# A change to a kernel

A Trainium2 kernel in raw Bass. Each change is traced through the code before it is run; then its result is given, and at the end why.

## The inputs

From the reference program:

~~~python
D_MODEL = 1024
BATCH = 1
SEQ = 512
DEPTH = 1
D_MIX = D_MODEL
HEAD_DIM = 64
RWKV_WIDTH = D_MIX // 2
SB_WIDTH = D_MIX - RWKV_WIDTH
RWKV_HEADS = RWKV_WIDTH // HEAD_DIM
SB_HEADS = SB_WIDTH // HEAD_DIM
DECAY_LORA = 64
ICLR_LORA = 64
SHIFT_COLS = 3 * RWKV_WIDTH + DECAY_LORA + ICLR_LORA
RWKV_COLS = SHIFT_COLS + RWKV_WIDTH
SB_COLS = 4 * SB_WIDTH
IN_COLS = RWKV_COLS + SB_COLS
Q_BLOCK = 128
NORM_EPS = 1e-6
GN_EPS = 64e-5
N_MIXERS = 4
CHUNK = 64
CONV_K = 5
PLE_DIM = 256
GDN_QK_HEADS = 8
GDN_V_HEADS = 16
GDN_HEAD_DIM = 128
GDN_KEY_WIDTH = GDN_QK_HEADS * GDN_HEAD_DIM
GDN_VAL_WIDTH = GDN_V_HEADS * GDN_HEAD_DIM
GDN_CONV_CH = 2 * GDN_KEY_WIDTH + GDN_VAL_WIDTH
GDN_IN = GDN_CONV_CH + GDN_VAL_WIDTH + 4 * GDN_V_HEADS
M2_D_INNER = 2 * D_MODEL
M2_HEAD_DIM = 64
M2_HEADS = M2_D_INNER // M2_HEAD_DIM
M2_GROUPS = 4
M2_HEADS_PER_GROUP = M2_HEADS // M2_GROUPS
M2_STATE = 128
M2_CONV_CH = M2_D_INNER + 2 * M2_GROUPS * M2_STATE
HG_EXPAND = 128
GLA_HEADS = 4
def setup_inputs(seed=0):
    out = dict(first_inputs(seed))
    for name, value in second_inputs(seed + 1).items():
        if name != "x":
            out[name + "_2"] = value
    return out
def setup_inputs(seed=0):
    import zlib
    import numpy as np
    out = dict(_drawn_inputs(seed))
    spreads = {}
    factors = {'decay_w2': 3.48,
     'k_k': 6.434,
     'k_a': 4.229,
     'rwkv_ln_w': 4.797,
     'rwkv_ln_b': 7.968,
     'sb_norm_g': 4.571,
     'gdn_norm_w_2': 5.218,
     'moe_b_group_2': 140.477,
     'moe_b_router_2': 18.805}
    for name, (base, spread) in spreads.items():
        noise = np.random.default_rng([zlib.crc32(name.encode()), seed]).standard_normal(out[name].shape)
        drawn = base * np.exp(spread * noise) if base else spread * noise
        out[name] = jnp.asarray(drawn.astype(out[name].dtype))
    for name, factor in factors.items():
        out[name] = (out[name] * factor).astype(out[name].dtype)
    return out
~~~

## The kernel

This version passes the check below. Parts that the changes do not touch are left out, as marked.

~~~python
from contextlib import ExitStack
import math
import numpy as np
import concourse.bass as bass
from concourse import mybir
F32 = mybir.dt.float32
BF16 = mybir.dt.bfloat16
U8 = mybir.dt.uint8
U32 = mybir.dt.uint32
I32 = mybir.dt.int32
ALU = mybir.AluOpType
ACT = mybir.ActivationFunctionType
X_AXIS = mybir.AxisListType.X
P = 128
SEQ, D = 512, 1024
NT = SEQ // P
ND = D // P
HD = 64
QB = 32
# ... lines 20 to 31 left out
LEVELS = 7
# ... lines 33 to 40 left out
    def step(self, name=None):
        self.k += 1
        if name is not None:
            self.names[name] = self.k
        n, self.owed = 1 + self.owed, 0
        return self.sem, self.unit * n
# ... lines 47 to 57 left out
    def at(self, name, i=None):
        if "steps" in self.names or "per iteration" in self.names:
            return self.sem, self.value(self.names[name], i)
        return self.sem, self.value(self.names.get(name, 1), i)
# ... lines 62 to 77 left out
def repeat(ap, n):
    return ap.unsqueeze(1).to_broadcast([ap.shape[0], n, ap.shape[1]])
def build(nc, a, out, book):
    ctx = ExitStack()
    def sb(name, shape, dt=F32):
# ... lines 83 to 91 left out
    ident = sb("ident", [P, P])
# ... lines 93 to 98 left out
    quad = sb("quad", [P, LEVELS - 1, 4, HD], U8)
# ... lines 100 to 108 left out
    ps = ctx.enter_context(nc.psum_tensor("ps", [P, 8, 512], F32))
    FIXED, FSLOTS = 4, P // 2
# ... lines 111 to 183 left out
        for name, at, n in PARAMS:
# ... lines 185 to 211 left out
    def _(pool):
# ... lines 213 to 215 left out
        def keep(out_, in_, pattern, op, base, mult):
            link(pool.affine_select(out=out_, in_=in_, pattern=pattern, compare_op=op, fill=0.0, base=base,
                                    channel_multiplier=mult))
# ... lines 219 to 221 left out
        pool.nop().then_inc(*su_pool.step("ident"))
# ... lines 223 to 236 left out
        for lv in range(LEVELS - 1):
# ... lines 238 to 259 left out
    def _(pe):
        pe.wait_ge(*su_pool.at("ident"))
        pe.wait_ge(c_in, 16)
        pe.transpose(ps[:, 1, 0:ND], crow[0:ND, :], ident[0:ND, 0:ND]).then_inc(*su_pe.step("c column"))
# ... lines 264 to 351 left out
    tok = take(NT, 3, P)
# ... lines 353 to 358 left out
    U = take(P)
    bonus = take(SEQ)
    maskQ = take(4, P)
    N_ = take(2, NT, P)
    TT_ = take(2, NT, P)
    Tc = take(2, NT, HD)
    TTc = take(2, NT, HD)
    Vc = take(2, NT, HD)
    HALF = (slice(0, HD), slice(HD, P))
    QUARTER = [slice(r * QB, r * QB + QB) for r in range(4)]
    WID = [SEQ - j * P for j in range(NT)]
    OFF = (0, 512, 1024, 896)
# ... lines 371 to 388 left out
    Q = yT[:, ND:2 * ND, :].rearrange("p k n -> p (k n)").rearrange("p (h c j t) -> p h c j t", h=2, c=NT, j=4)
    lo_pe, lo_dve, lo_act, lo_pool = steps("lora_products"), steps("lora_vector"), steps("lora_scalar"), steps("lora_pool")
    rw_pe, rw_dve, rw_act, rw_pool = steps("rwkv_products"), steps("rwkv_vector"), steps("rwkv_scalar"), steps("rwkv_pool")
# ... lines 392 to 404 left out
    def mixed_part(pe, bank, lo, hi):
        t, h, mm = bank // 2, bank % 2, None
        for i in range(lo, hi):
            k = MIX[i]
            mm = pe.matmul(ps[:, bank, :], yT[:, k, t * P:(t + 1) * P], wo1(k)[:, 512 * h:512 * h + 512], start=(i == 0), stop=(i == ND - 1))
        return mm
# ... lines 411 to 415 left out
    def _(sp):
# ... lines 417 to 428 left out
        def body(n, last):
# ... lines 430 to 436 left out
            if last:
# ... lines 438 to 442 left out
                sp.wait_ge(*rw_pe.at("sb O", n))
# ... lines 444 to 457 left out
    def _(pe):
# ... lines 459 to 480 left out
        KEPT = ["sb q", "sb k", "raw 0", "raw 1"]
        def next_products(n, lo, hi):
            for s in range(lo, hi):
                i, k = s // ND, s % ND
                w, j, name = NEXT[i]
                if k == 0 and i >= 2:
                    pe.wait_ge(*rw_act.at(KEPT[i - 2], n))
# ... lines 488 to 495 stand in the diff
            pe.wait_ge(*lo_act.end())
            pe.wait_ge(*lo_dve.end())
            pe.wait_ge(*lo_pool.end())
            pe.wait_ge(*rw_act.at("sb k", n - 1))
            for j in range(NT):
                for h in range(2):
                    r = slice(h * HD, h * HD + HD)
# ... lines 503 to 508 left out
            pe.wait_ge(*rw_act.at("raw 3", n - 1))
            pe.wait_ge(*rw2_in.at("in", n))
            for j in range(2):
                r = slice(j * HD, j * HD + HD)
# ... lines 513 to 547 left out
            for c in range(NT):
                cs = slice(c * P, c * P + P)
                if c == 1:
                    pe.wait_ge(*rw_dve.at("bonus", n))
                if c >= 2:
                    pe.wait_ge(*rw_act.at(f"tok {c - 2}", n))
                for j, src in enumerate((BK[:, 0, cs], BK[:, 1, cs], rkv[:, 2, cs])):
                    mm = pe.transpose(ps[:, 7 - c % 2, j * P:(j + 1) * P], src, ident[:])
                mm.then_inc(*rw_pe.step(f"tok {c}"))
            pe.wait_ge(*rw_act.at("sb weights 1", n))
            for c in range(NT):
                cs = slice(c * P, c * P + P)
                if c >= 2:
                    pe.wait_ge(*rw_dve.at(f"Q 1 {c - 2}", n))
                for part in range(2):
                    for h in range(2):
                        r = slice(h * HD, h * HD + HD)
                        ar = AR[r, c, :, :].rearrange("p j t -> p (j t)")
                        mm = pe.matmul(ps[:, 2 * (c % 2) + h, 256 * part:256 * part + 256], BK[r, part, cs], ar, start=True, stop=True)
                        if part:
                            mm.then_inc(*rw_pe.step(f"Q {h} {c}"))
                for h in range(2):
                    r = slice(h * HD, h * HD + HD)
# ... lines 571 to 583 stand in the diff
                    next_products(n, lo, hi)
# ... lines 585 to 592 stand in the diff
                    for h in range(2):
                        r = slice(h * HD, h * HD + HD)
# ... lines 595 to 659 stand in the diff
                    pe.wait_ge(*rw_act.at(f"RU {c - 1}", n))
                for h in range(2):
                    r = slice(h * HD, h * HD + HD)
                    mm = pe.matmul(ps[:, 0, r], Q[:, h, c, 2, :], tok[:, c, 2, r], start=(h == 0), stop=(c == 0 and h == 1), skip_group_check=True)
                if c:
# ... lines 665 to 673 left out
                for h in range(2):
                    r = slice(h * HD, h * HD + HD)
                    mm = pe.matmul(ps[:, 1, r], TT_[:, h, c, :], RU[:, r], start=True, stop=True)
                mm.then_inc(*rw_pe.step(f"U {c}"))
                fill(c, 1)
                if c < NT - 1:
                    pe.matmul(ps[:, 2, 0:P], tok[:, c, 1, :], tok[:, c, 2, :], start=True, stop=False)
                pe.wait_ge(*rw_act.at(f"U {c}", n))
                if c < NT - 1:
                    pe.matmul(ps[:, 2, 0:P], tok[:, c, 0, :], U, start=False, stop=True).then_inc(*rw_pe.step(f"S1 {c}"))
                fill(c, 2)
                for part in range(2):
                    for h in range(2):
                        r = slice(h * HD, h * HD + HD)
                        of = tok[:, c, 2, r] if part else U[:, r]
# ... lines 689 to 710 left out
    def _(act):
# ... lines 712 to 715 left out
        S = lo_act
# ... lines 717 to 723 left out
        for j in range(4):
            act.wait_ge(*lo_pe.at(f"proj {j}"))
            act.activation(mixraw[:, j, 1:SEQ + 1] if j < 3 else gpair, ps[:, FIRST[j], :], ACT.Copy).then_inc(*lo_act.step())
        QSCALE = (HD ** -0.5, 1.0)
        for j in range(2):
            act.wait_ge(*lo_pe.at(f"sb {j}"))
            act.activation(qk[:, j, :], ps[:, 5 + j, :], ACT.Copy, scale=QSCALE[j]).then_inc(*lo_act.step())
        lo_act.close()
        act.wait_ge(*lo_pool.end())
        S = rw_act
        rw_act.credit(act)
        def body(n, last):
# ... lines 736 to 753 left out
            act.activation(graw, ps[:, 7, :], ACT.Copy).then_inc(*rw_act.step("sb g"))
# ... lines 755 to 768 left out
            act.activation(vtok.rearrange("p t c -> p (t c)"), ps[:, 7, :], ACT.Copy).then_inc(*rw_act.step("sb v"))
            weights(1)
            for c in range(NT):
                act.wait_ge(*rw_pe.at(f"tok {c}", n))
                act.activation(tok[:, c, :, :].rearrange("p j t -> p (j t)"), ps[:, 7 - c % 2, 0:3 * P], ACT.Copy)\
                   .then_inc(*rw_act.step(f"tok {c}"))
# ... lines 775 to 778 left out
            for h in range(2):
                act.wait_ge(*rw_pe.at(f"A {h}", n))
                act.activation(N_[:, h, :, :].rearrange("p c t -> p (c t)"), ps[:, 4 + h, :], ACT.Copy)\
                   .then_inc(*rw_act.step(f"N {h}"))
            for lv in range(1, LEVELS):
# ... lines 784 to 794 stand in the diff
                    act.activation(osb, ps[:, 7, :], ACT.Copy).then_inc(*rw_act.step("sb O"))
                    act.activation(osq, ps[:, 7, :], ACT.Square).then_inc(*rw_act.step("sb O^2"))
            act.wait_ge(*rw_dve.at("sb sums eps", n))
            link(act.activation(osq, osq, ACT.Ln))
            act.activation(osq, osq, ACT.Exp, scale=-0.5).then_inc(*rw_act.step("sb rstd"))
            def keep(i, name):
                if last:
                    return rw_act.skip(name)
                act.wait_ge(*rw_pe.at(("sb q", "sb k", "proj 0", "proj 1", "proj 2", "projected")[i], n))
                src = ps[:, 5 + i % 2, :]
                if i < 2:
                    act.activation(qk[:, i, :], src, ACT.Copy, scale=QSCALE[i]).then_inc(*rw_act.step(name))
                elif i < 5:
# ... lines 808 to 813 stand in the diff
                act.activation(RU, ps[:, 0, 0:P], ACT.Copy).then_inc(*rw_act.step(f"RU {c}"))
                act.wait_ge(*rw_pe.at(f"U {c}", n))
# ... lines 816 to 822 stand in the diff
            act.wait_ge(*rw_dve.at("Y dev", n))
            act.activation(ysq, ysb, ACT.Square).then_inc(*rw_act.step("Y dev^2"))
            act.wait_ge(*rw_dve.at("var eps", n))
            link(act.activation(ysq, ysq, ACT.Ln))
            act.activation(ysq, ysq, ACT.Exp, scale=-0.5).then_inc(*rw_act.step("rstd"))
            keep(5, "raw 3")
# ... lines 829 to 834 left out
    def _(pool):
# ... lines 836 to 839 left out
        S = lo_pool
        link(pool.memset(TT_[HALF[1], :, :, HALF[0]], 0.0))
# ... lines 842 to 847 left out
        pool.tensor_copy(mask_by[:], ident[:]).then_inc(*lo_pool.step())
        def identity(S):
            pool.tensor_tensor(TTc.rearrange("p h c t -> p (h c) t"), repeat(identc[:], 2 * NT), repeat(ones[:, 0:HD], 2 * NT), ALU.mult)\
# ... lines 851 to 853 left out
        S = rw_pool
        rw_pool.credit(pool)
        def body(n, last):
# ... lines 857 to 863 left out
            for h in range(2):
                pool.wait_ge(*rw_dve.at(f"T {h} {LEVELS - 2}", n))
# ... lines 866 to 872 left out
    def _(dve):
# ... lines 874 to 879 left out
        S = lo_dve
# ... lines 881 to 895 left out
        S = rw_dve
        rw_dve.credit(dve)
        def body(n, last):
# ... lines 899 to 906 left out
            def softplus(h):
# ... lines 908 to 910 left out
                of = [spl[h][:, OFF[j]:OFF[j] + WID[j]] for j in range(NT)]
                link(dve.tensor_tensor(wt[:, h, 2 * P:3 * P], of[2][:, P:2 * P], of[3], ALU.add))
                dve.tensor_tensor(wt[:, h, 0:P], of[1][:, P:2 * P], of[2][:, 0:P], ALU.add).then_inc(*rw_dve.step())
                dve.tensor_tensor(wt[:, h, P:2 * P], of[1][:, 2 * P:3 * P], wt[:, h, 2 * P:3 * P], ALU.add)\
                   .then_inc(*rw_dve.step(f"sb sums {h}"))
            for j in (1, 0, 2):
                if j == 1:
                    dve.wait_ge(*lo_act.end())
                dve.wait_ge(*rw_act.at(f"raw {j}", n - 1))
# ... lines 920 to 925 left out
            dve.wait_ge(*rw_act.at("raw 3", n - 1))
# ... lines 927 to 955 left out
            for c in range(NT):
                for h in range(2):
                    dve.wait_ge(*rw_pe.at(f"Q {h} {c}", n))
                    dve.tensor_tensor(Q[:, h, c, :, :].rearrange("p j t -> p (j t)"), ps[:, 2 * (c % 2) + h, :],
                                      maskQ.rearrange("p j t -> p (j t)"), ALU.mult).then_inc(*rw_dve.step(f"Q {h} {c}"))
            dve.wait_ge(*rw_pool.at("identity", n - 1))
            dve.wait_ge(*rw_dve.last())
            for h in range(2):
                hold(dve).then_inc(*rw_dve.step())
                for q in HALF:
                    dve.copy_predicated(TTc[q, h, :, :], repeat(quad[q, 0, 0, :], NT), Q[q, h, :, 0, q]).then_inc(*rw_dve.step(f"T {h} 0"))
# ... lines 967 to 974 stand in the diff
            for lv in range(1, LEVELS):
# ... lines 976 to 986 stand in the diff
                if lv == 2:
                    dve.wait_ge(*rw_act.at("sb sigmoid", n))
                    dve.tensor_tensor(sgs, sgs, graw, ALU.mult).then_inc(*rw_dve.step())
                if lv == 5:
                    dve.wait_ge(*rw_pe.at("sb O sums", n))
                    dve.wait_ge(*rw_act.at("sb O^2", n))
                    dve.tensor_scalar(osq, ps[:, 0, :], 1.0 / HD, NORM_EPS, ALU.mult, ALU.add).then_inc(*rw_dve.step("sb sums eps"))
            for c in range(NT - 1):
                dve.wait_ge(*rw_pe.at(f"S1 {c}", n))
                for r in HALF:
                    if c == 0:
                        dve.tensor_scalar(S0[r, r], ps[r, 2, r], fac[r, 1, c:c + 1], None, ALU.mult).then_inc(*rw_dve.step("S0 1"))
                        continue
                    dve.tensor_tensor(S1[r, :], ps[r, 2, r], S0[r, r], ALU.add).then_inc(*rw_dve.step(f"S1 {c}"))
                if c:
                    dve.wait_ge(*rw_dve.at(f"S1 {c}", n))
                    for r in HALF:
# ... lines 1004 to 1032 left out
    def _(sp):
        after(sp, STICK)
        sp.dma_start(grow, flat("final_g").to_broadcast([P, D])).then_inc(o1_g, 16)
    @runs("tensor")
    def _(pe):
        def finished(t):
            for h in range(2):
                mixed_part(pe, 2 * t + h, 6, ND).then_inc(*o1_pe.step(f"y {t} {h}"))
        def turn_x(t):
            pe.wait_ge(*o1_dve.at(f"x {t}"))
            for k in range(ND):
                mm = pe.transpose(ps[:, 2 * t + k // 4, P * (k % 4):P * (k % 4) + P], xtok[:, t, k * P:(k + 1) * P], ident[:])
            mm.then_inc(*o1_pe.step(f"x^T {t}"))
        mixed_part(pe, 0, 3, 6)
        mixed_part(pe, 1, 0, 6)
        after(pe, STICK)
# ... lines 1049 to 1055 stand in the diff
        mixed_part(pe, 7, 0, 6)
        turn_x(2)
        finished(3)
        pe.wait_ge(wab_in, 16)
        for t in range(NT - 1):
            gate_columns(pe, t)
# ... lines 1062 to 1064 left out
    def _(act):
        def keep_xT(t):
            act.wait_ge(*o1_pe.at(f"x^T {t}"))
            act.activation(hT[:, :, t * P:(t + 1) * P], ps[:, 2 * t:2 * t + 2, :].rearrange("p b (k c) -> p (b k) c", k=4), ACT.Copy)\
# ... lines 1069 to 1170 left out
    def across(m):
        for e in range(2):
            to, of = QUARTER[2 * e:2 * e + 2][::1 if m % 4 < 2 else -1]
# ... lines 1174 to 1177 left out
    PLACE = {j: k for k, j in enumerate(ORDER)}
    @runs("sync")
    def _(sp):
# ... lines 1181 to 1185 left out
        sp.dma_start(alog, flat("gdn_a_log_2").to_broadcast([P, 32])).then_inc(ab_in, 16)
        sp.dma_start(dtb, flat("gdn_dt_bias_2").to_broadcast([P, 32])).then_inc(ab_in, 16)
        sp.dma_start(nw, flat("gdn_norm_w_2").to_broadcast([P, P])).then_inc(ab_in, 16)
# ... lines 1189 to 1192 left out
        for d in range(2):
            rows = gate_rows.flatten().rearrange("(a n) -> a n", a=1)[:, 48 * d * SEQ:(48 * d + 2) * SEQ]
            sp.dma_start(XD[:, 2 * d:2 * d + 2, :].rearrange("p b t -> p (b t)"), rows.to_broadcast([P, 2 * SEQ])).then_inc(gr_in.sem, 16)
# ... lines 1196 to 1200 left out
        def gate_sums_in(n):
            for d in range(2):
                at = slice((48 * d + 2 * n) * SEQ, (48 * d + 2 * n + 2) * SEQ) if isinstance(n, int) else bass.ds(n * 2 * SEQ + 48 * SEQ * d, 2 * SEQ)
                rows = gate_rows.flatten().rearrange("(a n) -> a n", a=1)[:, at]
                sp.dma_start(XD[:, 2 * d:2 * d + 2, :].rearrange("p b t -> p (b t)"), rows.to_broadcast([P, 2 * SEQ])).then_inc(*gr_in.step("in"))
# ... lines 1206 to 1223 left out
    def _(pe):
# ... lines 1225 to 1255 left out
        def z_part(s, t, ks=range(ND)):
            if t == 0 and ks[0] == 0:
                pe.wait_ge(*(gz_in.at("in", s.ago.i) if s.ago else (gz0_in, 16)))
                pe.wait_ge(*s.dve.at("norm eps 0", s.i))
                pe.wait_ge(*s.dve.at("norm eps 1", s.i))
            for k in ks:
                mm = pe.matmul(ps[:, 4 if t < 2 else 1, 256 * (t % 2):256 * (t % 2) + 256], hT[:, k, t * P:(t + 1) * P],
                               wz[:, k, :], start=(k == 0), stop=(k == ND - 1))
            if t % 2 and ks[-1] == ND - 1:
                mm.then_inc(*s.pe.step("z half" if t == 1 else "z"))
# ... lines 1266 to 1276 left out
        def solved(s, st):
            cc = blocks(st)
            if st == 0:
                pe.wait_ge(*s.ago.dve.at(f"T 1 {LEVELS - 1}", s.ago.i))
# ... lines 1281 to 1297 left out
        def attended(s, st):
            cc = blocks(st)
            pe.wait_ge(*s.act.at(f"v' {st}", s.i))
            if st:
                pe.wait_ge(*s.dve.at(f"o {st - 1}", s.i))
            if st == 1:
                pe.wait_ge(*s.dve.at("attention 2", s.i))
            for b in range(4):
                mm = pe.matmul(ps[:, 1, b * P:(b + 1) * P], attnT[:, cc[b // 2], b, :], vn[:, b, :], start=True, stop=True)
            mm.then_inc(*s.pe.step(f"o {st}"))
# ... lines 1308 to 1336 left out
        def k_tokens(s):
            pe.wait_ge(*s.act.at("z raw 0", s.i))
# ... lines 1339 to 1353 left out
        def levels(s, scan):
            for lv in range(1, LEVELS):
                top, joined = lv == LEVELS - 1, lv == LEVELS - 2
                for st in range(3):
                    if st < 2:
# ... lines 1359 to 1364 left out
                        if top:
                            for m in (0, 2, 1, 3, 4, 6, 5, 7):
                                to, of = HALF if m % 4 < 2 else HALF[::-1]
                                mm = pe.matmul(small(3 * g, m)[to, :], Nn[of, 2 * g + m // 4, m % 4, to], TTgc[of, g, m, :], start=True, stop=True)
                        elif joined:
                            for m in (0, 2, 1, 3, 4, 6, 5, 7):
                                for to, _, of, cols in across(m):
                                    mm = pe.matmul(small(3 * g, m)[to, cols], Nn[of, 2 * g + m // 4, m % 4, to], TTgc[of, g, m, cols], start=True, stop=True)
                        else:
                            for m in range(8):
                                for q in HALF:
                                    mm = pe.matmul(small(3 * g, m)[q, :], Nn[q, 2 * g + m // 4, m % 4, q], TTgc[q, g, m, :], start=True, stop=True)
                        mm.then_inc(*s.pe.step(f"V {g} {lv}"))
                        if top:
                            pe.wait_ge(*s.act.at(("k tokens", "v tokens")[g], s.i))
                            pe.nop().then_inc(admitted, 1)
                            for m in (0, 2, 1, 3, 4, 6, 5, 7):
                                q = HALF[m % 4 // 2]
                                mm = pe.matmul(small((4, 7)[g], m)[q, :], TTgc[q, g, m, :], ident[q, q], start=True, stop=True)
                            mm.then_inc(*s.pe.step(f"Tt {g} {lv}"))
                    if st == 0 and lv == 1:
                        z_part(s, 2, range(3))
# ... lines 1387 to 1397 stand in the diff
                        if not top:
                            pe.wait_ge(*s.dve.at(f"turned {g} {lv}", s.i))
                        pe.nop().then_inc(admitted, 1)
                        for m in (0, 2, 1, 3, 4, 6, 5, 7):
                            if joined:
                                for to, own, _, cols in across(m):
                                    mm = pe.matmul(small(3 * g + 2, m)[to, cols], Tgc[to, g, m, own], Vgc[to, g, m, cols], start=True, stop=True)
                            else:
                                for q in (HALF[m % 4 // 2],) if top else HALF:
# ... lines 1407 to 1412 left out
                if lv == 1:
                    z_part(s, 2, range(3, ND))
# ... lines 1415 to 1501 left out
    def _(act):
        def link(ins, S, name=None):
# ... lines 1504 to 1506 left out
        S = ab_act
# ... lines 1508 to 1517 left out
        def gate_sums():
            act.wait_ge(*ab_pe.at("rows"))
            for d in range(2):
                r = slice(32 * d, 32 * d + 32)
                act.activation(gcT[r, :], ps[r, 2 + d, :], ACT.Copy).then_inc(*S.step("rows"))
# ... lines 1523 to 1552 left out
        def keep_v(s, st):
# ... lines 1554 to 1556 left out
            act.activation(fl(vn), ps[:, 0, :], ACT.Copy).then_inc(*s.act.step(f"v' {st}"))
# ... lines 1558 to 1564 left out
        def identity(s):
            act.wait_ge(*s.dve.at("unit 0", s.i))
            act.wait_ge(*s.dve.at("unit 1", s.i))
            act.activation(Tgc.rearrange("p g m t -> p (g m) t"), repeat(identc[:], 16), ACT.Copy).then_inc(*s.act.step("identity"))
        def keep_v_tokens(s, c, d):
            act.wait_ge(*s.pe.at("v tokens", s.i))
            for b in (2 * d, 2 * d + 1):
                at = 256 * (c % 2) + P * (b % 2)
                act.activation(vtb[:, c, b, :], ps[:, 7 - c // 2, at:at + P], ACT.Copy, scale=pcg[:, 1, c, b:b + 1]).then_inc(*s.act.step("v tokens"))
        def place_T(s):
            for g in range(2):
                act.wait_ge(*s.dve.at(f"T {g} {LEVELS - 2}", s.i))
                for q in HALF:
                    act.activation(TTg[q, 2 * g:2 * g + 2, :, q].rearrange("p c b t -> p (c b) t"), TTgc[q, g, :, :], ACT.Copy).then_inc(*s.act.step("T placed"))
        def keep_z(s, half):
# ... lines 1580 to 1582 left out
            act.activation(zr[:, 2 * half:2 * half + 2, :].rearrange("p t c -> p (t c)"), ps[:, (4, 1)[half], :], ACT.Copy)\
               .then_inc(*s.act.step(f"z raw {half}"))
# ... lines 1585 to 1597 left out
        def keep_y(s, e, ago):
# ... lines 1599 to 1603 left out
            act.activation(yT[:, k, :], ps[:, 3 + e, :], ACT.Copy).then_inc(*s.act.step(f"{kind}y {e}"))
        def levels(s, scan):
# ... lines 1606 to 1608 left out
            act.activation(qkc, cv[:, 0:2, :], ACT.Copy).then_inc(*s.act.step("q k"))
            for lv in range(1, LEVELS):
                for g in range(2):
                    act.wait_ge(*s.pe.at(f"V {g} {lv}", s.i))
                    act.activation(Vgc[:, g, :, :].rearrange("p m t -> p (m t)"), ps[:, 3 * g, :], ACT.Copy).then_inc(*s.act.step(f"V {g} {lv}"))
                    if lv == LEVELS - 1:
                        act.wait_ge(*s.pe.at(f"Tt {g} {lv}", s.i))
                        act.activation(Tgc[:, g, :, :].rearrange("p m t -> p (m t)"), ps[:, (4, 7)[g], :], ACT.Copy).then_inc(*s.act.step(f"T {g} {lv}"))
# ... lines 1617 to 1624 left out
                if lv == 3:
                    act.wait_ge(*s.pe.at("k tokens", s.i))
                    act.activation(ktok.rearrange("p c t -> p (c t)"), ps[:, 4, :], ACT.Copy).then_inc(*s.act.step("k tokens"))
# ... lines 1628 to 1716 left out
    def _(dve):
        def link(ins, S, name=None):
# ... lines 1719 to 1721 left out
        S = ab_dve
# ... lines 1723 to 1767 left out
        def convolve(s, j):
            raw = ps[:, 6 + PLACE[j] % 2, :]
            dve.wait_ge(*s.act.at(f"centre {j}", s.i))
            for w in (1, 3, 0, 4):
                off = w - TAPS // 2
                to = slice(max(0, -off), SEQ - max(0, off))
                of = slice(max(0, off), SEQ - max(0, -off))
# ... lines 1775 to 1792 left out
        def triangle(s, c):
            dve.wait_ge(*s.pe.at("k k", s.i))
            dve.wait_ge(*s.act.at(f"D {c}", s.i))
            for b in range(4):
                dve.scalar_tensor_tensor(out=Nn[:, c, b, :], in0=XD[:, b, c * P:c * P + P], scalar=pcg[:, 2, c, b:b + 1],
                                         in1=ps[:, 5, c * P:(c + 1) * P], op0=ALU.mult, op1=ALU.mult).then_inc(*s.dve.step(f"N {c}"))
# ... lines 1799 to 1836 left out
        def z_clamped(s):
            for half in range(2):
                dve.wait_ge(*s.ago.act.at(f"z raw {half}", s.ago.i))
# ... lines 1840 to 1849 left out
        def z_weighted(s):
            dve.wait_ge(*s.dve.at("silu z", s.i))
            z8 = zg.rearrange("p c (e t) -> p (c e) t", e=2)
            dve.tensor_tensor(z8, z8, repeat(nw, 8), ALU.mult).then_inc(*s.dve.step("z weighted"))
# ... lines 1854 to 1870 left out
        def attention(s, c, of):
            dve.wait_ge(*of.act.at(f"D {c}", of.i))
            dve.wait_ge(*of.dve.at("qk masked", of.i))
            for d in range(2):
                dve.tensor_tensor(attnT[:, c, 2 * d:2 * d + 2, :], XD[:, 2 * d:2 * d + 2, c * P:c * P + P],
                                  repeat(qkm[:, c, d, :], 2), ALU.mult).then_inc(*s.dve.step(f"attention {c}"))
# ... lines 1877 to 1880 left out
        def put_blocks(s, g, lv):
# ... lines 1882 to 1884 left out
            if lv < LEVELS - 2:
                dve.wait_ge(*s.dve.at(f"T {g} {lv}", s.i))
                dve.transpose(Tgc[:, g, :, :].rearrange("p m t -> p (m t)"), TTgc[:, g, :, :].rearrange("p m t -> p (m t)"))\
                   .then_inc(*s.dve.step(f"turned {g} {lv + 1}"))
        k_, q_, v0, v1 = ORDER
        def first_level(s, g):
            dve.wait_ge(*s.dve.at("silu 2", s.i))
            dve.wait_ge(*s.act.at("identity", s.i))
            dve.wait_ge(*s.dve.at(f"N {2 * g + 1}", s.i))
            hold(dve).then_inc(*s.dve.step())
            for q in HALF:
                dve.copy_predicated(Tgc[q, g, :, :].rearrange("p (c b) t -> p c b t", c=2), first_block[q, :, :].unsqueeze(1).to_broadcast([HD, 2, 4, HD]),
                                    Nn[q, 2 * g:2 * g + 2, :, q]).then_inc(*s.dve.step(f"turned {g} 1"))
            dve.wait_ge(*s.dve.at(f"turned {g} 1", s.i))
            dve.transpose(TTgc[:, g, :, :].rearrange("p m t -> p (m t)"), Tgc[:, g, :, :].rearrange("p m t -> p (m t)")).then_inc(*s.dve.step(f"T {g} 0"))
        def levels(s, scan):
# ... lines 1901 to 1908 left out
            for lv in range(1, LEVELS):
                for g in range(2):
# ... lines 1911 to 1914 left out
                    for d in range(2):
                        q, b0 = HALF[d], slice(2 * d, 2 * d + 2)
                        dve.tensor_copy(TTg[q, 2 * g:2 * g + 2, b0, HALF[1 - d]], tiles4(ps[:, 3 * g + 2, :])[q, :, b0, :]).then_inc(*s.dve.step(f"T {g} {lv}"))
# ... lines 1918 to 2030 left out
    both = take(NT, NEXP)
    cnt, starts, held_by, key, pos, big, code = [take(NEXP) for _ in range(7)]
    iota = take(P)
    slot_rank, slot_fixed = take(P), take(FSLOTS)
# ... lines 2035 to 2066 left out
    o2_pe, o2_dve, o2_act, o2_pool = steps("out2_products"), steps("out2_vector"), steps("out2_scalar"), steps("out2_pool")
# ... lines 2068 to 2078 left out
    def weights(b, j, lane, of=piece):
# ... lines 2080 to 2086 left out
    def layernorm(dve, act_steps, S, t, which, name, eps, halves, parts=1):
# ... lines 2088 to 2110 left out
    def _(sp):
# ... lines 2112 to 2128 left out
        for w in range(2):
            for dst, name in ((lng, "ln_g_2"), (lnb, "ln_b_2")):
                sp.dma_start(dst[:, w, :], flat(name)[:, w * D:(w + 1) * D].to_broadcast([P, D])).then_inc(ln_in, 16)
# ... lines 2132 to 2211 left out
    def _(act):
        def keep_xT(t):
            act.wait_ge(*o2_pe.at(f"x^T {t}"))
            act.activation(hT[:, :, t * P:(t + 1) * P], ps[:, 2 * t:2 * t + 2, :].rearrange("p b (k c) -> p (b k) c", k=4), ACT.Copy)\
# ... lines 2216 to 2236 left out
        act.activation(dd, dd, ACT.Exp).then_inc(*o2_act.step("exp experts"))
        o2_act.close()
    @runs("gpsimd")
    def _(pool):
        after(pool, GDN)
# ... lines 2242 to 2252 stand in the diff
        pool.wait_ge(*o2_pool.last())
        pool.memset(held_by[:, 0:FIXED], float(FSLOTS)).then_inc(*o2_pool.step("constants"))
        pool.wait_ge(*o2_pe.at(f"h {NT - 1}"))
        pool.memset(xg, 0.0).then_inc(*o2_pool.step("token rows zeroed"))
        o2_pool.close()
# ... lines 2258 to 2267 left out
        S = of_tile("dve", i)
# ... lines 2269 to 2273 left out
        S = of_tile("dve", i)
# ... lines 2275 to 2280 left out
        S = of_tile("dve", i)
# ... lines 2282 to 2287 left out
    def _(dve):
# ... lines 2289 to 2308 left out
        dve.wait_ge(*o2_pool.at("constants"))
# ... lines 2310 to 2426 left out
        S = ex["dve"]
# ... lines 2428 to 2462 left out
        def column(dst, src, S, made=None):
# ... lines 2464 to 2479 left out
        S = ex0["pool"]
# ... lines 2481 to 2495 left out
        S = ex["pool"]
# ... lines 2497 to 2513 left out
        def projection(b, j, groups, of=piece):
# ... lines 2515 to 2531 left out
        S = ex0["pe"]
# ... lines 2533 to 2559 left out
        S = ex["pe"]
# ... lines 2561 to 2580 left out
    def _(act):
        def turned(b, S, name):
            for c in range(2):
                act.activation(xgT[:, b, 4 * c:4 * c + 4, :].rearrange("p k t -> p (k t)"), ps[:, c, :], ACT.Copy).then_inc(*S.step(name))
# ... lines 2585 to 2588 left out
        def tile(b, i):
# ... lines 2590 to 2593 left out
            act.activation(hgT[:, b, :, :].rearrange("p f t -> p (f t)"), ps[:, 4, 0:2 * P], ACT.Copy).then_inc(*S.step(f"h^T {b}"))
# ... lines 2595 to 2604 left out
        S = ex["act"]
# ... lines 2606 to 2691 left out
    def _(act):
# ... lines 2693 to 2698 left out
        act.activation(pT, ps[:, 0:2, :], ACT.Copy).then_inc(*fin_act.step("p^T"))
# ... lines 2700 to 2810 left out
~~~

## The check

Each version is built for the chip and then run in the instruction-level simulator with its race detector on. The run must end, and the outputs must be finite and agree with the reference within bounds. A version can fail by a data race, a semaphore race, a deadlock, NaN or inf, wrong values, a read of memory that it has not written, or a refusal by the build. The simulator fills memory that was never written with NaN and refuses most reads of bytes that still belong to an earlier tile.

## Change 1, to the kernel above

~~~diff
--- before.py
+++ after.py
@@ -488,8 +488,8 @@
                 mm = pe.matmul(ps[:, 5 + i % 2, :], w[:, k, j, :], hT[:, k, :], start=(k == 0), stop=(k == ND - 1))
                 if k == ND - 1:
                     mm.then_inc(*rw_pe.step(name))
-        SLOT = [0, 2, 4, 6, 8]
-        AMONG = (0, 1, 2, 2, 2, 3, 4, 5, 6)
+        AMONG = 14
+        SLOT = [14, 16, 18, 19, 21, 23, 25, 26, 28, 30, 31, 32, 34, 36, 37, 38, 40]
         rw_pe.credit(pe)
         def body(n, last):
             rw_pe.begin(n)
@@ -571,13 +571,10 @@
                     mm = pe.matmul(ps[:, 4 + h, cs], AR[r, c, 0, :], BK[r, 0, cs], start=True, stop=True)
                     if c == NT - 1:
                         mm.then_inc(*rw_pe.step(f"A {h}"))
-            pe.wait_ge(*rw_dve.at(f"Q 1 {NT - 1}", n))
-            for h in range(2):
-                pe.wait_ge(*rw_act.at(f"N {h}", n))
             def flipped(h, name):
                 q = HALF[0]
                 for c in range(NT):
-                    mm = pe.matmul(ps[q, (2, 7)[h], c * HD:(c + 1) * HD], TTc[q, h, c, :], ident[q, q], start=True, stop=True)
+                    mm = pe.matmul(crossed(h, NT + c)[q, :], TTc[q, h, c, :], ident[q, q], start=True, stop=True)
                 mm.then_inc(*rw_pe.step(name))
             def among_levels(lo, hi):
                 if not last:
@@ -585,8 +582,9 @@
                     return
                 if lo == 0:
                     pe.wait_ge(o1_in, 16 * ND)
-                mixed_part(pe, 5, AMONG[lo], AMONG[hi])
-                if hi == ND:
+                for e in range(12 * lo // AMONG, 12 * hi // AMONG):
+                    mixed_part(pe, 5 + e // 6, e % 6, e % 6 + 1)
+                if hi == AMONG:
                     rw_pe.skip(NEXT[0][2])
             def attended(js):
                 for j in js:
@@ -595,65 +593,85 @@
                         mm = pe.matmul(ps[r, 7, j * P:SEQ], vtok[:, j, r], wt[:, h, OFF[j]:OFF[j] + WID[j]], start=(j == 0),
                                        stop=(j == NT - 1))
                 return mm
+            def straight(h, k):
+                return ps[:, 1 + h, k * HD:(k + 1) * HD]
+            def crossed(h, k):
+                return ps[:, 3 + h, k * HD:(k + 1) * HD]
+            pe.wait_ge(*rw_act.at(f"tok {NT - 1}", n))
+            attended((0, 1))
             if not last:
                 pe.wait_ge(*sb_in.at("in", n))
+            pe.wait_ge(*rw_dve.at(f"Q 1 {NT - 1}", n))
+            for h in range(2):
+                pe.wait_ge(*rw_act.at(f"N {h}", n))
             among_levels(0, 2)
             for lv in range(1, LEVELS):
                 top, joined = lv == LEVELS - 1, lv == LEVELS - 2
                 for h in range(2):
                     pe.wait_ge(*rw_dve.at(f"T {h} {lv - 1}", n))
                     pe.nop().then_inc(admitted, 1)
-                    for c in range(NT):
-                        if top:
-                            mm = pe.matmul(ps[HALF[0], 1 + 3 * h, c * HD:(c + 1) * HD], N_[HALF[1], h, c, HALF[0]], TTc[HALF[1], h, c, :], start=True, stop=True)
-                        elif joined:
+                    if not top and not joined:
+                        for k in range(2):
+                            for q, o in (HALF, HALF[::-1]):
+                                pe.matmul(straight(h, k)[q, :], N_[q, h, k, q], TTc[q, h, k, :], start=True, stop=True)
+                                mm = pe.matmul(crossed(h, k)[o, :], N_[q, h, k + 2, q], TTc[q, h, k + 2, :], start=True, stop=True)
+                    else:
+                        for c in range(NT):
+                            if top:
+                                mm = pe.matmul(straight(h, c)[HALF[0], :], N_[HALF[1], h, c, HALF[0]], TTc[HALF[1], h, c, :], start=True, stop=True)
+                                continue
                             for to, of in (QUARTER[0:2], QUARTER[2:4]):
-                                mm = pe.matmul(ps[to, 1 + 3 * h, c * HD + QB:(c + 1) * HD], N_[of, h, c, to], TTc[of, h, c, QB:HD], start=True, stop=True)
-                        else:
-                            for q in HALF:
-                                mm = pe.matmul(ps[q, 1 + 3 * h, c * HD:(c + 1) * HD], N_[q, h, c, q], TTc[q, h, c, :], start=True, stop=True)
+                                mm = pe.matmul(straight(h, c)[to, QB:HD], N_[of, h, c, to], TTc[of, h, c, QB:HD], start=True, stop=True)
                     mm.then_inc(*rw_pe.step(f"V {h} {lv}"))
                     if top:
                         flipped(h, f"T {h} {lv}")
-                if lv < 3:
-                    mm = attended((0, 1) if lv == 1 else (2, 3))
-                    if lv == 2:
-                        mm.then_inc(*rw_pe.step("sb O"))
+                if lv == 1:
+                    attended((2, 3)).then_inc(*rw_pe.step("sb O"))
+                elif lv < 5:
+                    among_levels(2 * lv - 1, 2 * lv)
                 if lv == 5:
                     pe.wait_ge(*rw_act.at("sb O^2", n))
                     pe.matmul(ps[:, 0, :], pairs[:], osq, start=True, stop=True).then_inc(*rw_pe.step("sb O sums"))
+                    among_levels(9, 10)
                 if top:
-                    among_levels(6, 7)
+                    among_levels(12, 13)
                 for h in range(2):
                     pe.wait_ge(*rw_act.at(f"T {h} {lv}" if top else f"V {h} {lv}", n))
                     if not top:
                         pe.wait_ge(*rw_dve.at(f"turned {h} {lv}", n))
                     pe.nop().then_inc(admitted, 1)
-                    for c in range(NT):
-                        if joined:
+                    if not top and not joined:
+                        for k in range(2):
+                            for q, o in (HALF, HALF[::-1]):
+                                pe.matmul(straight(h, k + 2)[q, :], Tc[q, h, k, :], Vc[q, h, k, :], start=True, stop=True)
+                                mm = pe.matmul(crossed(h, k + 2)[o, :], Tc[q, h, k + 2, :], Vc[q, h, k + 2, :], start=True, stop=True)
+                    else:
+                        for c in range(NT):
+                            if top:
+                                mm = pe.matmul(crossed(h, c)[HALF[0], :], Tc[HALF[0], h, c, :], Vc[HALF[0], h, c, :], start=True, stop=True)
+                                continue
                             for to in QUARTER[::2]:
-                                mm = pe.matmul(ps[to, 3 + 3 * h, c * HD + QB:(c + 1) * HD], Tc[to, h, c, 0:QB], Vc[to, h, c, QB:HD], start=True, stop=True)
-                        else:
-                            for q in HALF[0:1] if top else HALF:
-                                mm = pe.matmul(ps[q, 3 + 3 * h, c * HD:(c + 1) * HD], Tc[q, h, c, :], Vc[q, h, c, :], start=True, stop=True)
+                                mm = pe.matmul(crossed(h, c)[to, QB:HD], Tc[to, h, c, 0:QB], Vc[to, h, c, QB:HD], start=True, stop=True)
                     mm.then_inc(*rw_pe.step(f"TT {h} {lv}"))
-                if lv in (3, 4, 5):
-                    among_levels(lv - 1 if lv < 5 else 4, lv if lv < 5 else 6)
-            among_levels(7, ND)
+                if lv < 5:
+                    among_levels(2 * lv, 2 * lv + 1)
+                if lv == 5:
+                    among_levels(10, 12)
+            among_levels(13, AMONG)
             for h in range(2):
                 pe.wait_ge(*rw_dve.at(f"T {h} {LEVELS - 1}", n))
                 pe.wait_ge(*rw_pool.at(f"TT {h}", n))
             pe.wait_ge(*rw_dve.at("sb sums eps", n))
             def fill(c, slot):
+                at = 4 * c + slot
                 if last:
-                    for s in range(ND + 8 * c + SLOT[slot], ND + 8 * c + SLOT[slot + 1]):
+                    for s in range(SLOT[at], SLOT[at + 1]):
                         if s % ND == ND - 1:
                             rw_pe.skip(NEXT[s // ND][2])
-                    at = 4 * c + slot
                     for e in range(12 * at // 16, 12 * (at + 1) // 16):
-                        mixed_part(pe, (6, 3)[e // 6], e % 6, e % 6 + 1)
+                        mixed_part(pe, 3 + e // 6, e % 6, e % 6 + 1)
                 else:
-                    next_products(n, ND + 8 * c + SLOT[slot], ND + 8 * c + SLOT[slot + 1])
+                    next_products(n, SLOT[at], SLOT[at + 1])
             for c in range(NT):
                 cs = slice(c * P, c * P + P)
                 if c:
@@ -784,11 +802,15 @@
                 for h in range(2):
                     q = HALF[0] if lv == LEVELS - 1 else slice(0, P)
                     act.wait_ge(*rw_pe.at(f"V {h} {lv}", n))
-                    act.activation(Vc[q, h, :, :].rearrange("p c t -> p (c t)"), ps[q, 1 + 3 * h, 0:NT * HD], ACT.Copy)\
-                       .then_inc(*rw_act.step(f"V {h} {lv}"))
+                    if lv < LEVELS - 2:
+                        act.activation(Vc[:, h, :, :].rearrange("p (g c) t -> p g (c t)", g=2), ps[:, 1 + h:4 + h:2, 0:P], ACT.Copy)\
+                           .then_inc(*rw_act.step(f"V {h} {lv}"))
+                    else:
+                        act.activation(Vc[q, h, :, :].rearrange("p c t -> p (c t)"), ps[q, 1 + h, 0:NT * HD], ACT.Copy)\
+                           .then_inc(*rw_act.step(f"V {h} {lv}"))
                     if lv == LEVELS - 1:
                         act.wait_ge(*rw_pe.at(f"T {h} {lv}", n))
-                        act.activation(Tc[q, h, :, :].rearrange("p c t -> p (c t)"), ps[q, (2, 7)[h], 0:NT * HD], ACT.Copy)\
+                        act.activation(Tc[q, h, :, :].rearrange("p c t -> p (c t)"), ps[q, 3 + h, 256:512], ACT.Copy)\
                            .then_inc(*rw_act.step(f"T {h} {lv}"))
                 if lv == 3:
                     act.wait_ge(*rw_pe.at("sb O", n))
@@ -808,6 +830,7 @@
                     act.activation(mixraw[:, i - 2, 1:SEQ + 1], src, ACT.Copy).then_inc(*rw_act.step(name))
                 else:
                     act.activation(gpair, src, ACT.Copy).then_inc(*rw_act.step(name))
+            keep(0, "sb q")
             act.wait_ge(*rw_dve.at("silu g", n))
             for c in range(NT):
                 act.wait_ge(*rw_pe.at(f"RU {c}", n))
@@ -816,7 +839,8 @@
                 if c:
                     act.wait_ge(*rw_pe.at(f"Y {c - 1}", n))
                 act.activation(U, ps[:, 1, 0:P], ACT.Copy).then_inc(*rw_act.step(f"U {c}"))
-                keep(c, ("sb q", "sb k", "raw 0", "raw 1")[c])
+                if c < NT - 1:
+                    keep(c + 1, ("sb k", "raw 0", "raw 1")[c])
             act.wait_ge(*rw_pe.at(f"Y {NT - 1}", n))
             act.activation(ysb, ps[:, 7, :], ACT.Copy).then_inc(*rw_act.step("Y"))
             keep(4, "raw 2")
@@ -967,8 +991,13 @@
             def turned(lv):
                 for h in range(2):
                     dve.wait_ge(*rw_dve.at(f"T {h} {lv - 1}", n))
-                    dve.transpose(Tc[:, h, :, :].rearrange("p c t -> p (c t)"), TTc[:, h, :, :].rearrange("p c t -> p (c t)"))\
-                       .then_inc(*rw_dve.step(f"turned {h} {lv}"))
+                    if lv == LEVELS - 2:
+                        dve.transpose(Tc[:, h, :, :].rearrange("p c t -> p (c t)"), TTc[:, h, :, :].rearrange("p c t -> p (c t)"))\
+                           .then_inc(*rw_dve.step(f"turned {h} {lv}"))
+                        continue
+                    for to, of, g in ((slice(0, P), slice(0, P), 0), (HALF[0], HALF[1], 1), (HALF[1], HALF[0], 1)):
+                        dve.transpose(Tc[to, h, 2 * g:2 * g + 2, :].rearrange("p c t -> p (c t)"),
+                                      TTc[of, h, 2 * g:2 * g + 2, :].rearrange("p c t -> p (c t)")).then_inc(*rw_dve.step(f"turned {h} {lv}"))
             turned(1)
             dve.wait_ge(*rw_act.at("sigmoid g", n))
             link(dve.tensor_tensor(sg, sg, gpair, ALU.mult), "silu g")
@@ -976,11 +1005,15 @@
                 for h in range(2):
                     dve.wait_ge(*rw_pe.at(f"TT {h} {lv}", n))
                     hold(dve).then_inc(*rw_dve.step())
-                    if lv < LEVELS - 1:
-                        dve.copy_predicated(TTc[:, h, :, :], repeat(quad[:, lv, 0, :], NT), ps[:, 3 + 3 * h, 0:NT * HD].rearrange("p (c t) -> p c t", c=NT))\
+                    if lv < LEVELS - 2:
+                        dve.copy_predicated(TTc[:, h, :, :].rearrange("p (g c) t -> p g c t", g=2),
+                                            quad[:, lv, 0, :].unsqueeze(1).unsqueeze(1).to_broadcast([P, 2, 2, HD]),
+                                            ps[:, 1 + h:4 + h:2, P:2 * P].rearrange("p g (c t) -> p g c t", c=2)).then_inc(*rw_dve.step(f"T {h} {lv}"))
+                    elif lv < LEVELS - 1:
+                        dve.copy_predicated(TTc[:, h, :, :], repeat(quad[:, lv, 0, :], NT), ps[:, 3 + h, 0:NT * HD].rearrange("p (c t) -> p c t", c=NT))\
                            .then_inc(*rw_dve.step(f"T {h} {lv}"))
                     else:
-                        dve.tensor_copy(TT_[HALF[0], h, :, HALF[1]], ps[HALF[0], 3 + 3 * h, 0:NT * HD].rearrange("p (c t) -> p c t", c=NT))\
+                        dve.tensor_copy(TT_[HALF[0], h, :, HALF[1]], ps[HALF[0], 3 + h, 0:NT * HD].rearrange("p (c t) -> p c t", c=NT))\
                            .then_inc(*rw_dve.step(f"T {h} {lv}"))
                 if lv < LEVELS - 2:
                     turned(lv + 1)
@@ -1049,7 +1082,6 @@
         finished(0)
         mixed_part(pe, 2, 0, 6)
         finished(1)
-        mixed_part(pe, 4, 0, 6)
         finished(2)
         turn_x(0)
         turn_x(1)
@@ -1387,11 +1419,11 @@
                     if st == 0 and joined:
                         z_part(s, 3, range(2))
                     if st == 1 and top:
-                        z_part(s, 3, range(4, ND))
+                        z_part(s, 3, range(6, ND))
                     if st:
                         g = st - 1
                         if g == 1 and joined:
-                            z_part(s, 3, range(2, 4))
+                            z_part(s, 3, range(2, 6))
                         pe.wait_ge(*s.act.at(f"T {g} {lv}" if top else f"V {g} {lv}", s.i))
                         if scan and lv == 1 and g == 0:
                             pe.wait_ge(*s.act.at(f"qS {NT - 1}", s.i))
@@ -2242,11 +2274,12 @@
         for j in range(EPG):
             pool.memset(desc[:, j:j + 1], float(EPG - j)).then_inc(*o2_pool.step())
         pool.iota(iota, [[1, P]], base=0, channel_multiplier=0, allow_small_or_imprecise_dtypes=True).then_inc(*o2_pool.step())
-        for base, n in ((0, 96 // 8), (96, 32 // 8)):
-            pool.iota(slot_rank[:, base:base + 8 * n].rearrange("p (a b) -> p a b", b=8), [[1, n], [n, 8]], base=base, channel_multiplier=0,
+        for at, base, step in ((64, 0, 24), (0, 8, 24), (32, 16, 24), (96, 96, 8)):
+            pool.iota(slot_rank[:, at:at + 32].rearrange("p (e j) -> p e j", j=4), [[1, 8], [step, 4]], base=base, channel_multiplier=0,
                       allow_small_or_imprecise_dtypes=True).then_inc(*o2_pool.step())
-        pool.iota(slot_fixed.rearrange("p (a b) -> p a b", b=8), [[1, FSLOTS // 8], [FSLOTS // 8, 8]], base=0, channel_multiplier=0,
-                  allow_small_or_imprecise_dtypes=True).then_inc(*o2_pool.step())
+        for at, base in ((0, 0), (32, 8)):
+            pool.iota(slot_fixed[:, at:at + 32].rearrange("p (e j) -> p e j", j=4), [[1, 8], [16, 4]], base=base, channel_multiplier=0,
+                      allow_small_or_imprecise_dtypes=True).then_inc(*o2_pool.step())
         pool.iota(tok8, [[P, 2 * NT]], base=-NOROW, channel_multiplier=1, allow_small_or_imprecise_dtypes=True).then_inc(*o2_pool.step())
         pool.iota(pidx, [[0, 1]], base=0, channel_multiplier=1, allow_small_or_imprecise_dtypes=True).then_inc(*o2_pool.step())
         pool.memset(held_by, 0.0).then_inc(*o2_pool.step())
~~~

### Trace

1. The diff, in order.
- PE: `AMONG` becomes 14 and `SLOT` gets 17 cumulative entries, 14 to 40.
- PE: the waits on Q 1 3 and N h move later. `flipped` moves to banks 3+h, columns 256:512. `among_levels` in the last body fills banks 5 and 6, and its skip test is now `hi == AMONG`.
- PE levels: `straight` uses banks 1+h and `crossed` banks 3+h. Blocks 2 and 3 cross halves, and sb O is produced at level 1.
- PE `fill`: table lookup, with banks 3 and 4 in the last body.
- ACT: V is copied from two banks, T from bank 3+h, and `keep` runs one slot earlier.
- DVE: `turned` swaps halves for c=2,3, and `copy_predicated` reads two banks.
- out1: bank 4's partial product is removed. GDN: z_part(3) is re-split. Pool: the slot iotas are permuted.

2. Are the crossed levels the same arithmetic? Take h=0, k=0, q=HALF[0], o=HALF[1].
- `straight(0,0)[q]` gets N_[q,0,0]ᵀ·TTc[q,0,0] in bank 1, columns 0:64.
- `crossed(0,0)[o]` gets block (q,2) in bank 3.
- ACT reads `ps[:, 1:4:2, 0:P]`, banks 1 and 3, so Vc[o,0,2] holds block (q,2).
- The second product contracts Tc[o,0,2] with Vc[o,0,2]. `turned` wrote Tc[HALF[1]] from TTc[HALF[0]], which matches. It lands in `crossed(0,2)[q]`, columns 128:192.
- DVE reads P:2P of both banks into TTc blocks 0,1 and 2,3.
For h=1, `2:5:2` gives banks 2 and 4. A 32x32-block transpose keeps the quarter order (2 to 0, 3 to 1). The mapping is right.

3. Do two row tiles collide in a bank and quadrant? At levels 1 to 4, in bank 1+h, partitions q come only from row group q. There, in bank 3+h, partitions o come only from row group q. At the joined level `straight` has to/of quarters (0,1) and (2,3), one row group per output quadrant. No collision there.

4. Are the joined and top reads written? At lv 5 ACT reads bank 1+h, 0:256. Columns 0:128 come from V and 128:256 from the second product, on all partitions. DVE reads bank 3+h, 0:256, likewise covered. At top `flipped` fills bank 3+h, 256:512, after DVE's T h 5. PE's top second product into bank 3+h waits on ACT's `T h 6`, so ACT has left the bank. The chain V → ACT → TT → DVE → next V also orders every reuse of bank 1+h. Closed by `pe.wait_ge(*rw_dve.at(f"T {h} {lv - 1}", n))`.

5. Are the early writes ordered? `attended((0, 1))` writes bank 7 after `tok 3`, which follows ACT's read of bank 7 for tok 2. Banks 1 to 5 are written only after Q 1 3 and both N waits. Bank 6 last held tok 3, which was waited for.

6. Product ranges outside the last body: (0,2); lv1 (2,3); lv2 (3,4),(4,5); lv3 (5,6),(6,7); lv4 (7,8),(8,9); lv5 (9,10),(10,12); top (12,13); then (13,14). They join, and fill runs 14 to 40, the old end.

7. Can fill and `keep` deadlock? s=16 falls in fill(0,1) and needs ACT `sb q`. keep(0) comes before RU 0 and its product finished at s=7. s=24 is in fill(1,1) and needs `sb k`, kept in c=0, with its product (s=15) in fill(0,0). s=32 is in fill(2,3) and needs `raw 0`, kept in c=1 after s=23 in fill(1,1). s=31 is in fill(2,2), before ACT must finish c=2. There is no cycle.

8. Do step numbers agree between the ordinary and last bodies? `step` does `self.k += 1` and `self.names[name] = self.k`. `at` computes `self.value(self.names[name], i)`, so one number per name serves every iteration. `skip` exists so that an absent step keeps its place, repaid through `owed`.
- Before: s=7 was in `among_levels(7, ND)`, and `hi == ND` put the skip at exactly that call.
- Now, ordinary body: `sb q` is stepped at s=7, in `among_levels(7, 8)` at lv 4, between V 1 4 and TT 0 4.
- Now, last body: the skip comes at `hi == AMONG`, in `among_levels(13, 14)`, after TT 1 6.

9. Numbers: let V 1 4 be number m. In the ordinary body, sb q is m+1, TT 0 4 is m+2 and TT 1 4 is m+3. In the last body TT 0 4 is m+1, TT 1 4 is m+2, and everything through TT 1 6 is one lower. The last body is traced after the ordinary one and overwrites the names. The lines for `begin`, `skip` and `value` are left out, but the single dictionary is printed.

10. Effect in an ordinary iteration: DVE's `rw_pe.at("TT 0 4", n)` asks for m+1, which the `sb q` increment meets. That increment precedes TT 0 4's matmuls, which still wait for ACT's V 0 4 and for `turned`. DVE may start `copy_predicated` on banks 1 and 3 and write TTc while PE has yet to write those banks. The Trainium skill's page on PSUM makes simultaneous PE and DVE access to one bank and quadrant a collision. Does `hold(dve)` close it? It is DVE's own step and waits for nothing on PE. The V 0 5 wait is also one low, met by TT 1 4.

11. If the ordinary numbers were kept instead, the last body's TT 1 6 wait would need an increment owed to the next PE step. PE makes that step only after DVE's `T 1 6`, which would hang. Overwriting by the printed `step` points to the race.

12. Remaining places. The last body's e ranges cover 0..11 in both `among_levels` and `fill`: banks 5, 6 and then 3, 4. Removing out1's bank 4 call therefore avoids double work. z_part(3) ks ranges 0:2, 2:6, 6:8 join and stay in bank 1. Slot ranks 8+e+24j, 16+e+24j and e+24j cover 0..95, and 96+e+8j covers 96..127. The fixed slots cover 0..63. Both are permutations; the lines that consume them are left out.

13. Weighing: banks, layouts and ranges close. The misplaced skip does not: the two bodies number lv 4 to lv 6 differently under one name table. The likely first failure is DVE or ACT passing a PE wait one step early and touching a bank PE is still writing, a data race. Less likely are a hang, or a pass if hidden code keeps separate numbers.

Verdict before the run: it fails with a data race (chance of passing: 25 in 100).

### Result

The version failed with a data race.

~~~text
PsumBankConflict: PSUM bank conflict (core 0): DVE READ(ps) and the earlier Activation READ(ps) both use PSUM bank 1, partitions 0-31, and nothing orders them: the earlier instruction is Activation instruction #86 and engine DVE is only synchronized with Activation instructions through #83.
Prior Instruction I-11398 : ACT Activation wait:S[rwkv_products]>=R[Activation_tmp_11395] out=[dt.float32@arena_set+17888:[[20480, 128], [1, 256]]] in=[dt.float32@ps_set+512:[[4096, 128], [1024, 2], [1, 128]], 0, 1, 0] func=ActivationFunctionType.Copy  update:S[rwkv_scalar]++1
Current Instruction I-8193 : DVE CopyPredicated out=[dt.float32@arena_set+17376:[[20480, 128], [1, 256]]] in=[dt.uint8@quad_set+1024:[[1536, 128], [0, 2], [0, 2], [1, 64]], dt.float32@ps_set+640:[[4096, 128], [1024, 2], [1, 128]]]  update:S[rwkv_vector]++1
~~~

## Trying a fix

Steps 8 to 10 found it. DVE's CopyPredicated at ps+640 follows an `rw_pe.at("TT 0 4", n)` met one step early, so Activation's `V 0 4` read (likely #86) is unordered; DVE knows Activation only through #83, likely `V 1 3`. The last body's skip must sit at s=7.

~~~diff
--- before.py
+++ after.py
@@ -585,5 +585,5 @@
                 for e in range(12 * lo // AMONG, 12 * hi // AMONG):
                     mixed_part(pe, 5 + e // 6, e % 6, e % 6 + 1)
-                if hi == AMONG:
+                if lo <= ND - 1 < hi:
                     rw_pe.skip(NEXT[0][2])
             def attended(js):
~~~

The last body now skips `sb q` in `among_levels(7, 8)`, between V 1 4 and TT 0 4, as the ordinary body steps it. The next PE step, TT 0 4, repays it, and nothing in the last body waits for `sb q` itself. Both bodies then number levels 4 to 6 alike. The skips in `fill` already match s=15, 23, 31 and 39. Remaining risk lies in later stages the stop hid: the last body's banks, `z_part` and the slot order. Chance of passing: 82 in 100.

The patched version passed the check.

The run confirms that the two bodies number their steps in agreement once the skip falls in `among_levels(7, 8)`; the patched version was not run on a chip. The patch cures the fault and adds no wait. It gives up no overlap and no part of the change, and no other printed skip is misplaced. That TT 0 4 repays the skip rests on the left-out lines of `skip`. The run tested the other hunks only together.

## Why change 1 failed

The rule is the code's own numbering: `self.names[name] = self.k` keeps one number per name for every iteration, so a skipped step must fall between the same named steps as the increment that it replaces. Before the change `among_levels(7, ND)` was the call that held both, and `hi == ND` matched it.

A chip could be harmed if the two reads overlap in time: the Trainium skill's page on PSUM says colliding reads raise an error and mostly return wrong data. DVE could also read before PE has written level 4's product (not run).

The trace in hindsight. Steps 8 to 10 decided it. Step 4 is false where it says that the chain V → ACT → TT → DVE → next V orders every reuse of bank 1+h: its TT → DVE link is the wait that passes early. Steps 9 and 10 found that, but did not take the claim back. Steps 10 and 13 looked to PE's writes as the other party, whereas the message names Activation's read; the early wait is the same. Step 9 rested on left-out `begin`, `skip` and `value` lines and on the last body overwriting the names. The message and the pass of the patched version, which moves only the skip, support that reading. They also settle step 10's doubt about `hold(dve)`. The hang of step 11 did not occur. The pass does not speak against the ranges and layouts closed in steps 2, 6 and 12.

To carry over. Where two bodies share one table of step numbers and one skips a step, check after any re-split of the work that the skip falls between the same named steps as the increment it replaces. A condition on the end of the range, such as `hi == AMONG`, goes wrong once the range outgrows the step.
